# Order of the two ScalarE exponentials (decay factors and growth factors) that open each DeltaNet chunk inversion, with the stage numbering they signal

A Trainium2 kernel in raw Bass, reviewed for correctness before it was run.

## The reference

~~~python
import math
import jax, jax.numpy as jnp
from jax import lax
import numpy as np
D_MODEL = 1024
BATCH = 1
SEQ = 256
DEPTH = 2
GRID_W = 64
CTX_LEN = 256
EPS = 1e-6
N_MOD = 9
DN_HEADS = 4
DN_HEAD_DIM = 128
DN_WIDTH = DN_HEADS * DN_HEAD_DIM
CONV_WIDTH = 3
DN_CHUNK = 64
DIFF_HEADS = 4
DIFF_QK_DIM = 64
DIFF_V_DIM = 2 * DIFF_QK_DIM
DIFF_WIDTH = DIFF_HEADS * DIFF_V_DIM
Q_BLOCK = 128
ROPE_BASE = 10000.0
RET_HEADS = 8
RET_KEY_DIM = D_MODEL // RET_HEADS
RET_VALUE_DIM = 2 * RET_KEY_DIM
RET_V_WIDTH = RET_HEADS * RET_VALUE_DIM
RET_CHUNK = 64
D_FF = 2816
N_AB_LAYERS = (DEPTH + 1) // 2
N_RET_LAYERS = DEPTH // 2
AB_SIZES = [DN_WIDTH] * 4 + [2 * DN_HEADS] * 2 + [DIFF_WIDTH] * 3
AB_IN = sum(AB_SIZES)
RET_SIZES = [RET_HEADS * RET_KEY_DIM] * 2 + [RET_V_WIDTH] * 2
RET_IN = sum(RET_SIZES)
kernel_name = "hybrid_deltanet_diffattn_retention_macaron_dit"
F32 = jnp.float32
def rms_norm(x, w=None):
    xf = x.astype(F32)
    y = xf * lax.rsqrt(jnp.mean(xf * xf, axis=-1, keepdims=True) + EPS)
    if w is not None:
        y = y * w.astype(F32)
    return y.astype(x.dtype)
def l2norm(t):
    return t * lax.rsqrt(jnp.sum(t * t, axis=-1, keepdims=True) + EPS)
def split_cols(p, sizes):
    return jnp.split(p, [int(s) for s in np.cumsum(sizes)[:-1]], axis=-1)
def to_heads(t, n):
    B, L, _ = t.shape
    return t.reshape(B, L, n, -1).transpose(0, 2, 1, 3)
def ada_in(x, g, m, s):
    return rms_norm(x, g) * (1 + m[:, 3 * s + 1][:, None, :]) + m[:, 3 * s][:, None, :]
def ada_gate(m, s):
    return m[:, 3 * s + 2][:, None, :]
def swiglu(h, w_in, w_out):
    g, u = jnp.split(h @ w_in, 2, axis=-1)
    return (jax.nn.silu(g) * u) @ w_out
def rotate_half(x):
    x1, x2 = jnp.split(x, 2, axis=-1)
    return jnp.concatenate([-x2, x1], axis=-1)
def rope(x, ang):
    cos = jnp.concatenate([jnp.cos(ang)] * 2, axis=-1)
    sin = jnp.concatenate([jnp.sin(ang)] * 2, axis=-1)
    return x * cos + rotate_half(x) * sin
def axial_angles(L):
    rows = L // GRID_W
    r, cidx = jnp.meshgrid(jnp.arange(rows), jnp.arange(GRID_W), indexing='ij')
    axis_dim = DIFF_QK_DIM // 2
    inv = ROPE_BASE ** (-jnp.arange(0, axis_dim, 2, dtype=F32) / axis_dim)
    return (r.reshape(-1).astype(F32)[:, None] * inv, cidx.reshape(-1).astype(F32)[:, None] * inv)
def axial_rope(x, ang_r, ang_c):
    xr, xc = jnp.split(x, 2, axis=-1)
    return jnp.concatenate([rope(xr, ang_r), rope(xc, ang_c)], axis=-1)
def short_conv(u, w):
    k = w.shape[0]
    return lax.conv_general_dilated(u, w.astype(u.dtype)[:, None, :], window_strides=(1,),
                                    padding=[(k // 2, k // 2)],
                                    dimension_numbers=('NWC', 'WIO', 'NWC'),
                                    feature_group_count=u.shape[-1])
def two_pass(fn, ctx_seqs, lat_seqs, S0):
    outs_c, outs_l = [], []
    for d in range(2):
        f = (lambda t: jnp.flip(t, 2)) if d == 1 else (lambda t: t)
        oc, S = fn(d, [f(t) for t in ctx_seqs], S0)
        ol, _ = fn(d, [f(t) for t in lat_seqs], S)
        outs_c.append(f(oc))
        outs_l.append(f(ol))
    return outs_c[0] + outs_c[1], outs_l[0] + outs_l[1]
def gated_delta_chunked(q, k, v, log_a, beta, S0):
    B, H, L, _ = q.shape
    dv = v.shape[-1]
    C = DN_CHUNK
    n = L // C
    q, k, v = (t.reshape(B, H, n, C, t.shape[-1]) for t in (q, k, v))
    log_a, beta = (t.reshape(B, H, n, C) for t in (log_a, beta))
    g = jnp.cumsum(log_a, axis=-1)
    tril = jnp.tril(jnp.ones((C, C), bool))
    strict = jnp.tril(jnp.ones((C, C), bool), -1)
    gamma = jnp.exp(jnp.where(tril, g[..., :, None] - g[..., None, :], -jnp.inf))
    kb = k * beta[..., None]
    lower = jnp.where(strict, jnp.einsum('bhnid,bhnjd->bhnij', kb, k) * gamma, 0.0)
    tmat = lower + jnp.eye(C, dtype=lower.dtype)
    solve = lambda rhs: lax.linalg.triangular_solve(tmat, rhs, left_side=True, lower=True,
                                                    unit_diagonal=True)
    u = solve(v * beta[..., None])
    w = solve(kb * jnp.exp(g)[..., None])
    qk = jnp.einsum('bhnid,bhnjd->bhnij', q, k) * gamma
    def step(S, inp):
        q_i, k_i, u_i, w_i, g_i, qk_i = inp
        v_new = u_i - jnp.einsum('bhcd,bhde->bhce', w_i, S)
        o = (jnp.einsum('bhcd,bhde->bhce', q_i * jnp.exp(g_i)[..., None], S)
             + jnp.einsum('bhij,bhje->bhie', qk_i, v_new))
        g_last = g_i[..., -1:]
        S = (S * jnp.exp(g_last)[..., None]
             + jnp.einsum('bhcd,bhce->bhde', k_i * jnp.exp(g_last - g_i)[..., None], v_new))
        return S, o
    xs = tuple(jnp.moveaxis(t, 2, 0) for t in (q, k, u, w, g, qk))
    S, o = lax.scan(step, S0, xs)
    return jnp.moveaxis(o, 0, 2).reshape(B, H, L, dv), S
def retention_chunked(q, k, v, log_gamma, S0):
    B, H, L, _ = q.shape
    dv = v.shape[-1]
    C = RET_CHUNK
    n = L // C
    q, k, v = (t.reshape(B, H, n, C, t.shape[-1]) for t in (q, k, v))
    pos = jnp.arange(C, dtype=F32)
    lg = log_gamma[:, None]
    tril = jnp.tril(jnp.ones((C, C), bool))
    dec = jnp.exp(jnp.where(tril, (pos[:, None] - pos[None, :]) * lg[:, :, None], -jnp.inf))
    o_inner = jnp.einsum('bhnij,bhnje->bhnie',
                         jnp.einsum('bhnid,bhnjd->bhnij', q, k) * dec[:, None], v)
    q_dec = jnp.exp(lg * (pos + 1))[:, :, None]
    k_dec = jnp.exp(lg * (C - 1 - pos))[:, :, None]
    c_dec = jnp.exp(log_gamma * C)[:, None, None]
    def step(S, inp):
        q_i, k_i, v_i, o_i = inp
        o = o_i + jnp.einsum('bhcd,bhde->bhce', q_i, S) * q_dec
        S = S * c_dec + jnp.einsum('bhcd,bhce->bhde', k_i * k_dec, v_i)
        return S, o
    xs = tuple(jnp.moveaxis(t, 2, 0) for t in (q, k, v, o_inner))
    S, o = lax.scan(step, S0, xs)
    return jnp.moveaxis(o, 0, 2).reshape(B, H, L, dv), S
def diff_attend(q, k, v, lam_full):
    s = jnp.einsum('bhmqd,bhmkd->bhmqk', q, k) * DIFF_QK_DIM ** -0.5
    p = jax.nn.softmax(s, axis=-1)
    return jnp.einsum('bhqk,bhkd->bhqd', p[:, :, 0] - lam_full * p[:, :, 1], v)
def ab_mixer(hc, hl, w_in, conv_w, A_log, dt_bias, dn_norm_w, lam, subln_w, w_out,
             layer_idx, with_ctx_out):
    pc = split_cols(hc @ w_in, AB_SIZES)
    pl = split_cols(hl @ w_in, AB_SIZES)
    B, L, _ = hl.shape
    A_log = A_log.astype(F32)
    dt_bias = dt_bias.astype(F32)
    def dn_seqs(p):
        q, k, v, _, a, b = p[:6]
        qkv = jax.nn.silu(short_conv(jnp.concatenate([q, k, v], axis=-1), conv_w)).astype(F32)
        q, k, v = (to_heads(t, DN_HEADS) for t in jnp.split(qkv, 3, axis=-1))
        q = l2norm(q) * DN_HEAD_DIM ** -0.5
        k = l2norm(k)
        Bs, Ls, _ = a.shape
        a = a.astype(F32).reshape(Bs, Ls, 2, DN_HEADS)
        b = b.astype(F32).reshape(Bs, Ls, 2, DN_HEADS)
        log_a = (-jnp.exp(A_log) * jax.nn.softplus(a + dt_bias)).transpose(0, 3, 1, 2)
        beta = jax.nn.sigmoid(b).transpose(0, 3, 1, 2)
        return [q, k, v, log_a, beta]
    S0 = jnp.zeros((B, DN_HEADS, DN_HEAD_DIM, DN_HEAD_DIM), F32)
    dn_fn = lambda d, s, S: gated_delta_chunked(s[0], s[1], s[2], s[3][..., d], s[4][..., d], S)
    dn_c, dn_l = two_pass(dn_fn, dn_seqs(pc), dn_seqs(pl), S0)
    def dn_merge(o, z):
        Bs, H, Ls, dv = o.shape
        y = rms_norm(o.transpose(0, 2, 1, 3), dn_norm_w) * jax.nn.silu(z.astype(F32)).reshape(Bs, Ls, H, dv)
        return y.reshape(Bs, Ls, H * dv)
    lambda_init = 0.8 - 0.6 * math.exp(-0.3 * layer_idx)
    lamf = lam.astype(F32)
    lam_full = jnp.exp(jnp.sum(lamf[0] * lamf[1])) - jnp.exp(jnp.sum(lamf[2] * lamf[3])) + lambda_init
    def diff_qkv(p):
        q, k, v = p[6:]
        Bs, Ls, _ = q.shape
        q, k = (t.astype(F32).reshape(Bs, Ls, DIFF_HEADS, 2, DIFF_QK_DIM).transpose(0, 2, 3, 1, 4)
                for t in (q, k))
        return q, k, to_heads(v, DIFF_HEADS).astype(F32)
    def diff_merge(o):
        Bs, H, Ls, dv = o.shape
        return (rms_norm(o, subln_w) * (1 - lambda_init)).transpose(0, 2, 1, 3).reshape(Bs, Ls, H * dv)
    qc, kc, vc = diff_qkv(pc)
    ql, kl, vl = diff_qkv(pl)
    ang_r, ang_c = axial_angles(L)
    ql, kl = axial_rope(ql, ang_r, ang_c), axial_rope(kl, ang_r, ang_c)
    k_all = jnp.concatenate([kc, kl], axis=3)
    v_all = jnp.concatenate([vc, vl], axis=2)
    nb = L // Q_BLOCK
    qb = jnp.moveaxis(ql.reshape(B, DIFF_HEADS, 2, nb, Q_BLOCK, DIFF_QK_DIM), 3, 0)
    ol = lax.map(lambda qi: diff_attend(qi, k_all, v_all, lam_full), qb)
    ol = jnp.moveaxis(ol, 0, 2).reshape(B, DIFF_HEADS, L, DIFF_V_DIM)
    y_l = jnp.concatenate([dn_merge(dn_l, pl[3]), diff_merge(ol)], axis=-1).astype(hl.dtype) @ w_out
    if not with_ctx_out:
        return None, y_l
    oc = diff_attend(qc, kc, vc, lam_full)
    y_c = jnp.concatenate([dn_merge(dn_c, pc[3]), diff_merge(oc)], axis=-1).astype(hc.dtype) @ w_out
    return y_c, y_l
def ret_mixer(hc, hl, w_in, decay_logit, w_out, with_ctx_out):
    def stream(h, rotate):
        q, k, v, g = split_cols(h @ w_in, RET_SIZES)
        q, k, v = (to_heads(t, RET_HEADS).astype(F32) for t in (q, k, v))
        if rotate:
            inv = ROPE_BASE ** (-jnp.linspace(0.0, 1.0, RET_KEY_DIM // 2, dtype=F32))
            ang = jnp.arange(h.shape[1], dtype=F32)[:, None] * inv
            q, k = rope(q, ang), rope(k, ang)
        return [q, k * RET_KEY_DIM ** -0.5, v], g
    sc, gc = stream(hc, False)
    sl, gl = stream(hl, True)
    log_gamma = jax.nn.log_sigmoid(decay_logit.astype(F32))
    S0 = jnp.zeros((hl.shape[0], RET_HEADS, RET_KEY_DIM, RET_VALUE_DIM), F32)
    ret_fn = lambda d, s, S: retention_chunked(s[0], s[1], s[2], log_gamma[d], S)
    oc, ol = two_pass(ret_fn, sc, sl, S0)
    def merge(o, g, dtype):
        Bs, H, Ls, dv = o.shape
        y = rms_norm(o.transpose(0, 2, 1, 3)).reshape(Bs, Ls, H * dv) * jax.nn.silu(g.astype(F32))
        return y.astype(dtype) @ w_out
    y_l = merge(ol, gl, hl.dtype)
    if not with_ctx_out:
        return None, y_l
    return merge(oc, gc, hc.dtype), y_l
def setup_inputs(seed: int = 0) -> dict:
    key = jax.random.key(seed)
    ks = jax.random.split(key, 24)
    nrm = lambda k, shape, s: jax.random.normal(k, shape, F32) * s
    x = nrm(ks[0], (BATCH, SEQ, D_MODEL), 1.0)
    c = nrm(ks[1], (BATCH, D_MODEL), 1.0)
    ctx = nrm(ks[2], (BATCH, CTX_LEN, D_MODEL), 1.0)
    c_ctx = nrm(ks[3], (D_MODEL,), 1.0)
    ada_w = nrm(ks[4], (DEPTH, D_MODEL, N_MOD * D_MODEL), D_MODEL ** -0.5)
    ada_b = nrm(ks[5], (DEPTH, N_MOD * D_MODEL), 0.01)
    norm_w = 1.0 + nrm(ks[6], (DEPTH, 3, D_MODEL), 0.02)
    final_norm_w = 1.0 + nrm(ks[7], (D_MODEL,), 0.02)
    ffn_w_in = nrm(ks[8], (DEPTH, 2, D_MODEL, 2 * D_FF), D_MODEL ** -0.5)
    ffn_w_out = nrm(ks[9], (DEPTH, 2, D_FF, D_MODEL), D_FF ** -0.5)
    ab_w_in = nrm(ks[10], (N_AB_LAYERS, D_MODEL, AB_IN), D_MODEL ** -0.5)
    ab_conv_w = nrm(ks[11], (N_AB_LAYERS, CONV_WIDTH, 3 * DN_WIDTH), CONV_WIDTH ** -0.5)
    dn_A_log = jnp.log(jax.random.uniform(ks[12], (N_AB_LAYERS, 2, DN_HEADS), F32, 1.0, 16.0))
    dt = jnp.exp(jax.random.uniform(ks[13], (N_AB_LAYERS, 2, DN_HEADS), F32,
                                    math.log(1e-3), math.log(1e-1)))
    dn_dt_bias = dt + jnp.log(-jnp.expm1(-dt))
    dn_norm_w = 1.0 + nrm(ks[14], (N_AB_LAYERS, DN_HEAD_DIM), 0.02)
    diff_lambda = nrm(ks[15], (N_AB_LAYERS, 4, DIFF_QK_DIM), 0.1)
    diff_subln_w = 1.0 + nrm(ks[16], (N_AB_LAYERS, DIFF_V_DIM), 0.02)
    ab_w_out = nrm(ks[17], (N_AB_LAYERS, DN_WIDTH + DIFF_WIDTH, D_MODEL), (DN_WIDTH + DIFF_WIDTH) ** -0.5)
    ret_w_in = nrm(ks[18], (N_RET_LAYERS, D_MODEL, RET_IN), D_MODEL ** -0.5)
    base_logit = jnp.asarray(np.log(2.0 ** (5.0 + np.arange(RET_HEADS)) - 1.0).astype(np.float32))
    ret_decay_logit = base_logit + nrm(ks[19], (N_RET_LAYERS, 2, RET_HEADS), 0.1)
    ret_w_out = nrm(ks[20], (N_RET_LAYERS, RET_V_WIDTH, D_MODEL), RET_V_WIDTH ** -0.5)
    return {"x": x, "c": c, "ctx": ctx, "c_ctx": c_ctx, "ada_w": ada_w, "ada_b": ada_b,
            "norm_w": norm_w, "final_norm_w": final_norm_w, "ffn_w_in": ffn_w_in,
            "ffn_w_out": ffn_w_out, "ab_w_in": ab_w_in, "ab_conv_w": ab_conv_w,
            "dn_A_log": dn_A_log, "dn_dt_bias": dn_dt_bias, "dn_norm_w": dn_norm_w,
            "diff_lambda": diff_lambda, "diff_subln_w": diff_subln_w, "ab_w_out": ab_w_out,
            "ret_w_in": ret_w_in, "ret_decay_logit": ret_decay_logit, "ret_w_out": ret_w_out}
def reference(x, c, ctx, c_ctx, ada_w, ada_b, norm_w, final_norm_w, ffn_w_in, ffn_w_out,
              ab_w_in, ab_conv_w, dn_A_log, dn_dt_bias, dn_norm_w, diff_lambda, diff_subln_w,
              ab_w_out, ret_w_in, ret_decay_logit, ret_w_out):
    xc = ctx
    s_lat = jax.nn.silu(c)
    s_ctx = jax.nn.silu(c_ctx)[None]
    for l in range(DEPTH):
        last = l == DEPTH - 1
        m_lat = (s_lat @ ada_w[l] + ada_b[l]).reshape(-1, N_MOD, D_MODEL)
        m_ctx = (s_ctx @ ada_w[l] + ada_b[l]).reshape(1, N_MOD, D_MODEL)
        x = x + 0.5 * ada_gate(m_lat, 0) * swiglu(ada_in(x, norm_w[l, 0], m_lat, 0), ffn_w_in[l, 0], ffn_w_out[l, 0])
        xc = xc + 0.5 * ada_gate(m_ctx, 0) * swiglu(ada_in(xc, norm_w[l, 0], m_ctx, 0), ffn_w_in[l, 0], ffn_w_out[l, 0])
        hl = ada_in(x, norm_w[l, 1], m_lat, 1)
        hc = ada_in(xc, norm_w[l, 1], m_ctx, 1)
        i = l // 2
        if l % 2 == 0:
            yc, yl = ab_mixer(hc, hl, ab_w_in[i], ab_conv_w[i], dn_A_log[i], dn_dt_bias[i],
                              dn_norm_w[i], diff_lambda[i], diff_subln_w[i], ab_w_out[i],
                              l, not last)
        else:
            yc, yl = ret_mixer(hc, hl, ret_w_in[i], ret_decay_logit[i], ret_w_out[i], not last)
        x = x + ada_gate(m_lat, 1) * yl
        x = x + 0.5 * ada_gate(m_lat, 2) * swiglu(ada_in(x, norm_w[l, 2], m_lat, 2), ffn_w_in[l, 1], ffn_w_out[l, 1])
        if not last:
            xc = xc + ada_gate(m_ctx, 1) * yc
            xc = xc + 0.5 * ada_gate(m_ctx, 2) * swiglu(ada_in(xc, norm_w[l, 2], m_ctx, 2), ffn_w_in[l, 1], ffn_w_out[l, 1])
    return rms_norm(x, final_norm_w)
_drawn_inputs = setup_inputs
def setup_inputs(seed=0):
    import zlib
    import numpy as np
    out = dict(_drawn_inputs(seed))
    spreads = {}
    factors = {}
    for name, (base, spread) in spreads.items():
        noise = np.random.default_rng([zlib.crc32(name.encode()), seed]).standard_normal(out[name].shape)
        drawn = base * np.exp(spread * noise) if base else spread * noise
        out[name] = __import__('jax').numpy.asarray(drawn.astype(out[name].dtype))
    for name, factor in factors.items():
        out[name] = (out[name] * factor).astype(out[name].dtype)
    return out
~~~

## The kernel before

This version failed with a data race:

~~~text
PsumBankConflict: PSUM bank conflict (core 0): DVE READ(ps) and the earlier Activation READ(ps) both use PSUM bank 0, partitions 0-31, and nothing orders them: the earlier instruction is Activation instruction #279 and engine DVE is only synchronized with Activation instructions through #277. Two engines may not access one 2048-byte PSUM bank within the same 32-partition quadrant at the same time, reads included and whether or not their bytes overlap (here partitions 0-127 on Activation and 0-127 on DVE): the bank is one single-ported RAM per partition and the hardware does not arbitrate. On trn2 the NEFF runs to completion and NRT reports TRAINIUM_NC_ERROR_TYPE_PSUM_COLLISION (NRT_EXEC_COMPLETED_WITH_ERR, code 1004), a colliding read can return corrupted data and a colliding Activation or DVE write is mostly dropped; measured for every pairing of a PE write, an Activation read or write and a DVE read or write in one block, clean across quadrants and across banks. Order the two with a semaphore wait, or put them on different banks. (neuron-cc's scheduler fences such pairs, in a pass concourse does not run; Tile serializes the accesses to each PSUM bank.)
Prior Instruction I-1771 : ACT Activation wait:S[dn_products0]>=1 out=[dt.float32@grown0_91_set:[[1024, 128], [1, 1024]]] in=[dt.float32@ps_set:[[4096, 128], [1, 1024]], 0, 1, 0] func=ActivationFunctionType.Exp  update:S[dn_scalar0]++1
[cut]
~~~

Parts that the change does not touch are left out, as marked.

~~~python
import math
import numpy as np
import concourse.bass as bass
from concourse import mybir
F32 = mybir.dt.float32
F32R = mybir.dt.float32r
BF16 = mybir.dt.bfloat16
ALU = mybir.AluOpType
ACT = mybir.ActivationFunctionType
AX = mybir.AxisListType
P = 128
D = 1024
KD = D // P
SEQ = 256
T = 2 * SEQ
NT = T // P
FF = 2816
NF = FF // P
FA, FB = 12, 10
DNH, DFH, RH = 4, 4, 8
EPS = 1e-6
LAMBDA_INIT = 0.8 - 0.6 * math.exp(0.0)
NADA = 2 * 9 * KD
CTX, LAT = slice(0, SEQ), slice(SEQ, T)
NEG = -1.0e30
LEVELS = 7
C_ID, C_ONE, C_TRIF, C_TRIB, C_CUTF, C_CUTB, C_ROTD, C_ROTR = range(8)
C_COSD, C_SIND = 8 * P, 8 * P + SEQ
NCONST = 8 * P + 2 * SEQ
def constants():
# ... lines 31 to 53 left out
    const = np.concatenate([np.asarray(b, f32) for b in blocks] + [np.cos(ang), np.sin(ang)], axis=1)
    levels = np.zeros((LEVELS, P, P), f32)
    for s in range(LEVELS):
        b = 1 << s
        m = ((n // (2 * b)) == (j // (2 * b))) & ((n // b) % 2 == 1) & ((j // b) % 2 == 0)
        levels[s] = m | m.T
    levels = np.ascontiguousarray(levels.transpose(1, 0, 2).reshape(P, LEVELS * P))
    ii = np.arange(SEQ)[None, :].astype(f32)
    jj = np.arange(SEQ)[:, None].astype(f32)
# ... lines 63 to 68 left out
class Tally:
# ... lines 70 to 80 left out
    def leave(self, rounds):
        assert self.n - self.at == self.k, (self.n, self.at, self.k)
        self.n = self.at + rounds * self.k
        self.i = self.k = 0
def stages(names):
    return {name: n + 1 for n, name in enumerate(names)}
def build(nc, a):
    sems = {}
    def sem(name):
        if name not in sems:
            sems[name] = nc.alloc_semaphore(name)
# ... lines 92 to 132 left out
    KB = 1024
# ... lines 134 to 139 left out
    dn_sq, _ = put("dn_sq", [P, 2, DNH, T], at=at_r + 48 * KB)
    decay, coup, cut, xb, nrm, trn, turned, k_decay, eg, q_eg = ([None, None] for _ in range(10))
    state, v_new, resid = ([None, None] for _ in range(3))
    spots = [at_r + (48 + 2 * i) * KB for i in range(8)] + [at_h + 2 * KB * i for i in range(12)]
    for c in range(2):
# ... lines 145 to 152 left out
        turned[c], _ = put(f"turned{c}", [P, DNH, P], at=s0[9])
        eg[c], _ = put(f"grown{c}", [P, 2, DNH, P], at=at_ring + (0, 16)[c] * KB + 4 * KB)
        q_eg[c], _ = put(f"q_grown{c}", [P, 2, DNH, P], at=(at_sil, at_prod)[c])
    for d in range(2):
        state[d], _ = put(f"state{d}", [P, DNH, P], at=at_ring - 16 * KB + (4 + 2 * d) * KB)
        v_new[d], _ = put(f"v_new{d}", [P, DNH, P], at=at_ring - 8 * KB + (4 + 2 * d) * KB)
        resid[d], _ = put(f"resid{d}", [P, DNH, P], at=at_ring + 8 * KB + (4 + 2 * d) * KB)
    levels, _ = put("levels", [P, LEVELS * P], at=at_r + 64 * KB)
    g_sums, _ = put("g_sums", [P, 3, 32], at=at_r + 68 * KB)
    g_rest, _ = put("g_rest", [P, 2, 32], at=at_r + 68 * KB + 512)
# ... lines 163 to 180 left out
    ps = nc.alloc_psum_tensor("ps", [P, 8, 512], F32)
    NRM = 4
# ... lines 183 to 218 left out
    R = {r[0]: r for r in runs}
    STEPS = sum(r[2] for r in runs)
    ELEMS = [r[3] for r in runs for _ in range(r[2])]
# ... lines 222 to 272 left out
    RESIDENT = 9
    ADA_SHIFT = KD
    ADA_START = 2 * KD
# ... lines 276 to 316 left out
    ADA_BEFORE_DN = ADA_START + 60 + 2
# ... lines 318 to 411 left out
    ALL = slice(0, T)
# ... lines 413 to 562 left out
    BOTH = ((0, CTX), (1, LAT))
    ONLY = ((1, LAT),)
# ... lines 565 to 737 left out
    S_AB = R["ab"][1]
    S_Z_END = R["about"][1]
# ... lines 740 to 777 left out
    def act_softplus(act, n, use):
        act.wait_ge(abs_ready, use)
        act.activation(G_EXP[:, 0:n], G_ABS[:, 0:n], ACT.Exp, scale=-1.0).then_inc(exp_ready, 1)
    rot_done, rope_done = sem("rot_done"), sem("rope_done")
    dv_turned, dv_done = sem("dv_turned"), sem("dv_done")
# ... lines 783 to 786 left out
    ATTN = [(h, qt, SEQ if qt < 2 else T) for h in range(DFH) for qt in range(NT)]
    S_DIFF_END = R["conv"][1]
    DV_BANKS = (4, 5, 6, 4)
# ... lines 790 to 840 left out
    def act_diff(act):
        act.wait_ge(lam_sum, 1)
        act.activation(attn_s[:, 2:4], attn_s[:, 0:2], ACT.Exp).then_inc(lam_exp, 1)
        for t in range(NT):
            act.wait_ge(dv_turned, t + 1)
            act.activation(df_v[:, t].rearrange("p h d -> p (h d)"), ps[:, DV_BANKS[t], :], ACT.Copy) \
               .then_inc(dv_done, 1)
        for n in range(len(ATTN) + 2):
            if n < len(ATTN):
# ... lines 850 to 853 left out
                for m in range(2):
                    last = act.activation(at_probs[n % 2][:, m, 0:nk], ps[:, 2 * (n % 2) + m, 0:nk], ACT.Exp,
                                          bias=st[:, 2 + m:3 + m], scale=0.125, accum_out=st[:, 4 + m:5 + m])
                last.then_inc(probs_done, 1)
# ... lines 858 to 953 left out
            for side, (dst, src, tap) in enumerate(((slice(1, SEQ), slice(0, SEQ - 1), 0), (slice(0, SEQ - 1), slice(1, SEQ), 2))):
                for u in range(2):
                    out = prod[:, u, :].rearrange("p (a t) -> p a t", a=2)[:, :, dst]
                    tap_w = conv_w[:, bass.ds(2 * r + u, 1), tap:tap + 1].rearrange("p a b -> p (a b)")
                    last = dve.scalar_tensor_tensor(
                        out=out, in0=ps[:, 2 * slot + u, :].rearrange("p (a t) -> p a t", a=2)[:, :, src],
                        scalar=tap_w, in1=out, op0=ALU.mult, op1=ALU.add)
                if side == 0:
                    order_v.inc(last)
                    order_v.wait_by(dve)
            last.then_inc(acc_free, 1)
            if ahead:
                split_lo(dve, s + 2, slot, ahead)
        walk(dve, "conv", body, tallies=((order_v, 2),))
        def z_body(s, slot, r, ahead):
            dve.wait_ge(step_done, s + 1)
            dve.wait_ge(conv_out, 6 + r)
            dve.tensor_copy(prod[:], ps[:, 2 * slot:2 * slot + 2, :]).then_inc(acc_free, 1)
            split_lo(dve, s + 2, slot, ahead)
            if r == 0:
                dve.wait_ge(qk_rooted, 1)
                dve.reciprocal(qk_inv[:], qk_root[:]).then_inc(qk_inverse, 1)
                dve.wait_ge(qk_inverse, 1)
                order_v.inc(dve.tensor_scalar(qk_inv[:, 0], qk_inv[:, 0], P ** -0.5, None, ALU.mult))
                order_v.wait_by(dve)
        walk(dve, "z", z_body)
    def pe_ab16(pe):
        pe_ready(pe, S_AB)
        products(pe, ps[:, 2 * (S_AB % 2), :], S_AB % 2, 0, KD, lambda k: h_hi[:, k, :], lambda k: h_lo[:, k, :]) \
            .then_inc(step_done, 1)
    def pe_turn_ab16(pe):
        pe.wait_ge(acc_free, S_AB + 3)
        for t in range(NT):
            mm = pe.transpose(ps[:, 7, t * P:(t + 1) * P], sil[:, 1, t * P:(t + 1) * P], ident)
        mm.then_inc(ab_turned, 1)
    def dve_ab16(dve):
        dve.wait_ge(step_done, S_AB + 1)
        dve.tensor_copy(sil[:, 1], ps[:, 2 * (S_AB % 2), :]).then_inc(acc_free, 1)
        split_lo(dve, S_AB + 2, S_AB % 2, ELEMS[S_AB + 2])
    def dve_place_ab16(dve):
        dve.wait_ge(ab_turned, 1)
        dve.tensor_copy(ab_raw[:], ps[:, 7, :].rearrange("p (t n) -> p t n", t=NT)[:, :, 0:16]).then_inc(ab_placed, 1)
    def act_gate_exps(act):
        act_softplus(act, 32, 1)
        act.wait_ge(ab_placed, 1)
        act.activation(ab_tok, gate_in[:, 0, :], ACT.Exp)
        act.activation(g_tmp.rearrange("p (t n) -> p t n", t=NT), ab_raw[:, :, 8:16], ACT.Exp, scale=-1.0) \
           .then_inc(gate_exp, 1)
    def dve_gates(dve):
        dve.wait_ge(ab_placed, 1)
        y = G_Y.rearrange("p (t n) -> p t n", t=NT)
        order_v.inc(dve.tensor_tensor(y, ab_raw[:, :, 0:8], gate_in[:, 1, :].rearrange("p (t n) -> p t n", t=NT), ALU.add))
        order_v.wait_by(dve)
        dve_softplus(dve, G_Y, G_OUT, 32, 1)
        dve.wait_ge(gate_exp, 1)
        dve.scalar_tensor_tensor(out=log_decay, in0=G_OUT, scalar=-1.0, in1=ab_tok, op0=ALU.mult, op1=ALU.mult)
        order_v.inc(dve.tensor_scalar(g_tmp, g_tmp, 1.0, None, ALU.add))
        order_v.wait_by(dve)
        dve.reciprocal(beta, g_tmp).then_inc(gates_ready, 1)
    df_squared, df_summed, df_rooted, df_scaled = (sem(f"df_{n}") for n in ("squared", "summed", "rooted", "scaled"))
    df_turned, df_placed = sem("df_turned"), sem("df_placed")
    df_stat = [small[:, 64 + 16 * n:80 + 16 * n] for n in range(3)]
    df_heads = df_o[:].rearrange("p t h d -> p (t h) d")
    def act_df_norm(act):
        act.wait_ge(attn_out, len(ATTN))
        act.wait_ge(mixed_done, len(ATTN))
        act.activation(df_sq[:], df_heads, ACT.Square).then_inc(df_squared, 1)
        act.wait_ge(df_summed, 1)
        act.activation(df_stat[1], df_stat[0], ACT.Sqrt, bias=vecs[:, 2:3], scale=1.0 / P).then_inc(df_rooted, 1)
    def dve_df_norm(dve):
        dve.wait_ge(df_squared, 1)
        dve.tensor_reduce(df_stat[0], df_sq[:], AX.X, ALU.add).then_inc(df_summed, 1)
        dve.wait_ge(df_rooted, 1)
        order_v.inc(dve.reciprocal(df_stat[2], df_stat[1]))
        order_v.wait_by(dve)
        dve.tensor_tensor(df_heads, df_heads, spread(df_stat[2], P), ALU.mult).then_inc(df_scaled, 1)
    def pe_turn_df(pe):
        pe.wait_ge(df_scaled, 1)
        for t in range(NT):
            if t >= 2:
                pe.wait_ge(df_placed, t - 1)
            else:
                pe.wait_ge(qk_rooted, 1)
            for h in range(DFH):
                mm = pe.transpose(ps[:, (7, 4)[t % 2], h * P:(h + 1) * P], df_o[:, t, h, :], ident)
            mm.then_inc(df_turned, 1)
    def act_turn_df(act):
        for t in range(NT):
            act.wait_ge(df_turned, t + 1)
            act.activation(y_df[:, :, t * P:(t + 1) * P], ps[:, (7, 4)[t % 2], :].rearrange("p (h d) -> p h d", h=4),
                           ACT.Copy, scale=vecs[:, 1:2]).then_inc(df_placed, 1)
    def pe_qk_sums(pe):
        pe.wait_ge(qk_squared, 1)
        for w in range(2):
            for t in range(NT):
                for h in range(DNH):
                    col = 16 * w + 4 * t + h
                    mm = pe.matmul(ps[:, NRM, col:col + 1], dn_sq[:, w, h, t * P:(t + 1) * P], ones[:, 0:1],
                                   start=col == 0, stop=True, skip_group_check=True)
        mm.then_inc(qk_summed, 1)
    def pe_turn_kv(pe):
        pe.wait_ge(acc_free, S_Z_END + 2)
        pe.wait_ge(qk_inverse, 1)
        for t in range(NT):
            tt = slice(t * P, (t + 1) * P)
            if t >= 2:
                pe.wait_ge(k_tok_done, t - 1)
                pe.wait_ge(v_tok_done, t - 1)
            for h in range(DNH):
                mm = pe.transpose(ps[:, t % 2, h * P:(h + 1) * P], dn[:, 1, h, tt], ident)
            mm.then_inc(k_turned, 1)
            for h in range(DNH):
                mm = pe.transpose(ps[:, 2 + t % 2, h * P:(h + 1) * P], dn[:, 2, h, tt], ident)
            mm.then_inc(v_turned_dn, 1)
            if t:
                pe_turn_back(pe, t - 1)
        pe_turn_back(pe, NT - 1)
    def pe_turn_back(pe, t):
        pe.wait_ge(k_tok_done, t + 1)
        if t >= 2:
            pe.wait_ge(k_feat_done, t - 1)
        for h in range(DNH):
            mm = pe.transpose(ps[:, 5 + t % 2, h * P:(h + 1) * P], k_tok[:, t, h, :], ident)
        mm.then_inc(k_back, 1)
    def act_turn_kv(act):
        act_turn_df(act)
        act.dma_start(levels[:], a["levels"]).then_inc(levels_ready, 16)
        for t in range(NT + 1):
            if t < NT:
                act.wait_ge(v_turned_dn, t + 1)
                act.activation(v_tok[:, t].rearrange("p h d -> p (h d)"), ps[:, 2 + t % 2, :], ACT.Copy) \
                   .then_inc(v_tok_done, 1)
            if t:
                act.wait_ge(k_back, t)
                act.activation(dn[:, 1, :, (t - 1) * P:t * P],
                               ps[:, 6 - t % 2, :].rearrange("p (h d) -> p h d", h=4), ACT.Copy).then_inc(k_feat_done, 1)
        act.wait_ge(acc_free, S_Z_END + 2)
        act_silu_z(act, 1)
    def dve_turn_kv(dve):
        for t in range(NT):
            dve.wait_ge(k_turned, t + 1)
            dve.tensor_tensor(k_tok[:, t], ps[:, t % 2, :].rearrange("p (h d) -> p h d", h=4),
                              spread(qk_inv[:, 1, t, :], P), ALU.mult).then_inc(k_tok_done, 1)
    INV_PE = stages(["G", "KK", "QK", "X0"] + [f"{n}{l}" for l in range(1, LEVELS - 1) for n in "XCT"]
                    + [f"X{LEVELS - 1}", f"T{LEVELS - 1}"])
    INV_ACT = stages(["EG", "DEC", "FILL"] + [f"{n}{l}" for l in range(1, LEVELS) for n in "QX"])
    INV_DVE = stages(["ARG", "SYS", "M0", "N0", "T0", "M1"]
                     + ["M2", "N1", "T1", "GRAM", "M3", "N2", "T2", "QE", "M4", "N3", "T3", "KE",
                        "M5", "N4", "T4", "M6", "N5", "T5", "T6", "KD"])
    RUNS = [(s, b) for s in range(2) for b in range(2)]
    def first(s, b):
        return s == 0 and b == 0
    def last(s, b):
        return s == 1 and b == 1
    ST_PE = stages([f"{n}{s}{b}" for s, b in RUNS for n in ("KS", "V", "O", "S")
                    if not (n == "KS" and first(s, b)) and not (n == "S" and last(s, b))])
    ST_DVE = stages([f"{n}{s}{b}" for s, b in RUNS for n in ("R", "VN", "OUT", "ST")
                     if not (n == "R" and first(s, b)) and not (n == "ST" and last(s, b))
                     and not (n == "OUT" and b == 0)])
    iv_pe, iv_act, iv_dve = ([sem(f"dn_{n}{c}") for c in range(2)] for n in ("products", "scalar", "vector"))
    st_pe, st_act, st_dve = ([sem(f"dn_scan_{n}{d}") for d in range(2)] for n in ("products", "scalar", "vector"))
    g_summed, g_read, g_ready, g_grown = (sem(f"dn_g_{n}") for n in ("summed", "read", "ready", "grown"))
    CUTS, TRIS = (C_CUTF, C_CUTB), (C_TRIF, C_TRIB)
    def inv(eng, which, table, c, s, stage):
        eng.wait_ge(which[c], s * len(table) + table[stage])
    def scan(eng, which, table, d, stage):
        eng.wait_ge(which[d], table[stage])
    def chunk(d, s, b):
        return 2 * s + (b if d == 0 else 1 - b)
    def heads(buf):
        return buf[:].rearrange("p h d -> p (h d)")
    def crossed(buf, l, h=None, other=False):
        ap, w = buf[:], 1 << l
        dims = [[P, DNH], [2, P // 2]] if l == 0 else [[2 * w, (DNH if h is None else 1) * P // (2 * w)]]
        dims = [list(ap.ap[0])] + dims + [[DNH * P + (-w if other else w), 2]] + ([[1, w]] if l else [])
        return bass.AP(ap.tensor, (w if other else 0) + (0 if h is None else P * h), dims)
    def parted(ap, l):
        if l == 0:
            return ap.rearrange("p (h m s) -> p h m s", h=DNH, s=2)
        return ap.rearrange("p (m s r) -> p m s r", s=2, r=1 << l)
    ident_parted = bass.AP(const[:].tensor, C_ID * P, [list(const[:].ap[0]), [0, DNH], [2, P // 2], [1, 2]])
    ident_other = bass.AP(const[:].tensor, C_ID * P + 1, [list(const[:].ap[0]), [0, DNH], [2, P // 2], [-1, 2]])
    def bank(n, d):
        return ps[:, 4 * d + n, :]
    def bank4(n, d):
        return bank(n, d).rearrange("p (h d) -> p h d", h=4)
    def both(ap):
        return ap.unsqueeze(1).to_broadcast([P, 2, DNH, P])
    def gate4(buf, tt, d):
        return buf[:, tt * 8 + 4 * d:tt * 8 + 4 * d + 4]
    def gate8(buf, tt):
        return buf[:, tt * 8:tt * 8 + 8].rearrange("p (d h) -> p d h", d=2).unsqueeze(3).to_broadcast([P, 2, DNH, P])
    def pe_deltanet(pe):
        pe.wait_ge(df_placed, NT)
        pe.wait_ge(gates_ready, 1)
        for n, m in enumerate((C_TRIF, C_TRIB, C_ONE)):
            mm = pe.matmul(ps[:, 7, n * 32:(n + 1) * 32], c_(m), log_decay, start=True, stop=True)
        mm.then_inc(g_summed, 1)
        pe.wait_ge(qk_inverse, 1)
        pe.wait_ge(k_feat_done, NT)
        pe.wait_ge(k_tok_done, NT)
        pe.wait_ge(v_tok_done, NT)
        for s in range(2):
            pe_invert(pe, s)
            for b in range(2):
                pe_scan(pe, s, b)
    def pe_invert(pe, s):
        for c in range(2):
            tt = 2 * s + c
            if s == 1:
                for d in range(2):
                    scan(pe, st_dve, ST_DVE, d, "OUT01")
                    scan(pe, st_dve, ST_DVE, d, "ST01")
            for d in range(2):
                for h in range(DNH):
                    col = tt * 8 + 4 * d + h
                    mm = pe.matmul(bank(d, c)[:, h * P:(h + 1) * P], log_decay[:, col:col + 1].to_broadcast([P, P]),
                                   c_(TRIS[d]), start=True, stop=True)
            mm.then_inc(iv_pe[c], 1)
            k = [dn[:, 1, h, tt * P:(tt + 1) * P] for h in range(DNH)]
            for h in range(DNH):
                mm = pe.matmul(bank(2, c)[:, h * P:(h + 1) * P], k[h], k[h], start=True, stop=True)
            mm.then_inc(iv_pe[c], 1)
            if c == 1 and s == 0:
                pe.wait_ge(g_read, 1)
            for h in range(DNH):
                mm = pe.matmul(bank(3, c)[:, h * P:(h + 1) * P], k[h], dn[:, 0, h, tt * P:(tt + 1) * P],
                               start=True, stop=True)
            mm.then_inc(iv_pe[c], 1)
        for c in range(2):
            inv(pe, iv_act, INV_ACT, c, s, "EG")
            inv(pe, iv_dve, INV_DVE, c, s, "M0")
            for h in range(DNH):
                mm = pe.transpose(bank(0, c)[:, h * P:(h + 1) * P], cut[c][:, h, :], ident)
            mm.then_inc(iv_pe[c], 1)
        for l in range(1, LEVELS):
            for c in range(2):
                inv(pe, iv_act, INV_ACT, c, s, "FILL")
                inv(pe, iv_dve, INV_DVE, c, s, f"N{l - 1}")
                inv(pe, iv_dve, INV_DVE, c, s, f"M{l}")
                for h in range(DNH):
                    mm = pe.matmul(bank(0, c)[:, h * P:(h + 1) * P], cut[c][:, h, :], crossed(nrm[c], l, h),
                                   start=True, stop=True)
                mm.then_inc(iv_pe[c], 1)
            for c in range(2):
                inv(pe, iv_act, INV_ACT, c, s, f"X{l}")
                if l < LEVELS - 1:
                    for h in range(DNH):
                        mm = pe.matmul(bank(1, c)[:, h * P:(h + 1) * P], turned[c][:, h, :], xb[c][:, h, :],
                                       start=True, stop=True)
                    mm.then_inc(iv_pe[c], 1)
                for h in range(DNH):
                    mm = pe.matmul(bank(2, c)[:, h * P:(h + 1) * P], xb[c][:, h, :], turned[c][:, h, :],
                                   start=True, stop=True)
                mm.then_inc(iv_pe[c], 1)
    def pe_scan(pe, s, b):
        step = f"{s}{b}"
        before = f"{(2 * s + b - 1) // 2}{(b + 1) % 2}"
        if b == 0:
            for c in range(2):
                inv(pe, iv_dve, INV_DVE, c, s, "T6")
        if not first(s, b):
            for d in range(2):
                c = chunk(d, s, b) % 2
                scan(pe, st_dve, ST_DVE, d, "ST" + before)
                inv(pe, iv_dve, INV_DVE, c, s, "KE")
                for h in range(DNH):
                    mm = pe.matmul(bank(0, d)[:, h * P:(h + 1) * P], eg[c][:, d, h, :], state[d][:, h, :],
                                   start=True, stop=True)
                mm.then_inc(st_pe[d], 1)
            for d in range(2):
                c = chunk(d, s, b) % 2
                if b == 1:
                    scan(pe, st_act, ST_ACT, d, f"OUT{s}0")
                else:
                    scan(pe, st_dve, ST_DVE, d, "OUT" + before)
                for h in range(DNH):
                    pe.matmul(bank(2, d)[:, h * P:(h + 1) * P], q_eg[c][:, d, h, :], state[d][:, h, :],
                              start=h == 0, stop=False, skip_group_check=True)
        for d in range(2):
            tt = chunk(d, s, b)
            if not first(s, b):
                scan(pe, st_dve, ST_DVE, d, "R" + step)
            for h in range(DNH):
                r = v_tok[:, tt, h, :] if first(s, b) else resid[d][:, h, :]
                mm = pe.matmul(bank(1, d)[:, h * P:(h + 1) * P], trn[tt % 2][:, 1 - d, h, :], r, start=True, stop=True)
            mm.then_inc(st_pe[d], 1)
        for d in range(2):
            c = chunk(d, s, b) % 2
            scan(pe, st_dve, ST_DVE, d, "VN" + step)
            for h in range(DNH):
                mm = pe.matmul(bank(2, d)[:, h * P:(h + 1) * P], decay[c][:, d, h, :], v_new[d][:, h, :],
                               start=first(s, b), stop=True, skip_group_check=True)
            mm.then_inc(st_pe[d], 1)
            if not last(s, b):
                inv(pe, iv_dve, INV_DVE, c, s, "KD")
                for h in range(DNH):
                    mm = pe.matmul(bank(3, d)[:, h * P:(h + 1) * P], k_decay[c][:, d, h, :], v_new[d][:, h, :],
                                   start=True, stop=True)
                mm.then_inc(st_pe[d], 1)
    ST_ACT = stages(["OUT00", "OUT10"])
    def act_deltanet(act):
        act.wait_ge(g_ready, 1)
        act.activation(g_exps[:], g_rest[:], ACT.Exp).then_inc(g_grown, 1)
        for s in range(2):
            for c in range(2):
                if s == 1:
                    for d in range(2):
                        scan(act, st_pe, ST_PE, d, "S01")
                inv(act, iv_pe, INV_PE, c, s, "G")
                act.activation(eg[c][:].rearrange("p d h n -> p (d h n)"),
                               ps[:, 4 * c:4 * c + 2, :].rearrange("p b n -> p (b n)"), ACT.Exp).then_inc(iv_act[c], 1)
            for c in range(2):
                inv(act, iv_dve, INV_DVE, c, s, "ARG")
                flat = decay[c][:].rearrange("p d h n -> p (d h n)")
                act.activation(flat, flat, ACT.Exp).then_inc(iv_act[c], 1)
            for c in range(2):
                act.activation(crossed(nrm[c], 0, other=True), ident_other, ACT.Copy)
                act.activation(crossed(trn[c], 0, other=True), ident_other, ACT.Copy).then_inc(iv_act[c], 1)
            for l in range(1, LEVELS):
                for c in range(2):
                    inv(act, iv_dve, INV_DVE, c, s, f"T{l - 1}")
                    if l == 1:
                        inv(act, iv_act, INV_ACT, c, s, "FILL")
                    act.activation(parted(heads(turned[c]), l), crossed(trn[c], l), ACT.Copy).then_inc(iv_act[c], 1)
                for c in range(2):
                    inv(act, iv_pe, INV_PE, c, s, f"X{l}")
                    act.activation(heads(xb[c]), bank(0, c), ACT.Copy).then_inc(iv_act[c], 1)
            for d in range(2):
                scan(act, st_pe, ST_PE, d, f"O{s}0")
                act.activation(dn_o[:, chunk(d, s, 0)].rearrange("p h d -> p (h d)"), bank(2, d), ACT.Copy) \
                   .then_inc(st_act[d], 1)
    def dve_deltanet(dve):
        dve.wait_ge(levels_ready, 16)
        dve.wait_ge(g_summed, 1)
        dve.tensor_copy(g_sums[:], ps[:, 7, 0:96].rearrange("p (w n) -> p w n", w=3)).then_inc(g_read, 1)
        dve.wait_ge(g_read, 1)
        for d in range(2):
            rest, g, total = (ap.rearrange("p (t d h) -> p t d h", t=NT, d=2)[:, :, d, :]
                              for ap in (g_rest[:, 0], g_sums[:, d], g_sums[:, 2]))
            dve.tensor_tensor(rest, total, g, ALU.subtract)
        dve.tensor_copy(g_rest[:, 1], g_sums[:, 2]).then_inc(g_ready, 1)
        dve.wait_ge(conv_out, 8)
        for s in range(2):
            dve_invert(dve, s)
            for b in range(2):
                dve_scan(dve, s, b)
    def dve_invert(dve, s):
        def mask(c, l):
            dve.tensor_tensor(cut[c][:], coup[c][:], over(levels[:, l * P:(l + 1) * P], 4), ALU.mult) \
               .then_inc(iv_dve[c], 1)
        for c in range(2):
            inv(dve, iv_pe, INV_PE, c, s, "G")
            for d in range(2):
                for h in range(DNH):
                    col = (2 * s + c) * 8 + 4 * d + h
                    op = dve.scalar_tensor_tensor(out=decay[c][:, d, h, :], in0=bank4(d, c)[:, h, :],
                                                  scalar=g_sums[:, d, col:col + 1], in1=c_(CUTS[d]),
                                                  op0=ALU.subtract, op1=ALU.min)
            op.then_inc(iv_dve[c], 1)
        for c in range(2):
            tt = 2 * s + c
            inv(dve, iv_act, INV_ACT, c, s, "DEC")
            order_v.inc(dve.tensor_tensor(coup[c][:], decay[c][:, 1], spread(gate4(beta, tt, 1), P), ALU.mult))
            order_v.wait_by(dve)
            for h in range(DNH):
                op = dve.scalar_tensor_tensor(out=coup[c][:, h, :], in0=decay[c][:, 0, h, :],
                                              scalar=gate4(beta, tt, 0)[:, h:h + 1], in1=coup[c][:, h, :],
                                              op0=ALU.mult, op1=ALU.add)
            order_v.inc(op)
            order_v.wait_by(dve)
            inv(dve, iv_pe, INV_PE, c, s, "KK")
            dve.tensor_tensor(coup[c][:], coup[c][:], bank4(2, c), ALU.mult).then_inc(iv_dve[c], 1)
            inv(dve, iv_dve, INV_DVE, c, s, "SYS")
            mask(c, 0)
        for c in range(2):
            inv(dve, iv_pe, INV_PE, c, s, "X0")
            dve.tensor_tensor(crossed(nrm[c], 0), ident_parted, parted(bank(0, c), 0), ALU.subtract).then_inc(iv_dve[c], 1)
            inv(dve, iv_dve, INV_DVE, c, s, "M0")
            dve.tensor_tensor(crossed(trn[c], 0), ident_parted, parted(heads(cut[c]), 0), ALU.subtract) \
               .then_inc(iv_dve[c], 1)
            mask(c, 1)
        for l in range(1, LEVELS - 1):
            for c in range(2):
                inv(dve, iv_pe, INV_PE, c, s, f"X{l}")
                mask(c, l + 1)
            for c in range(2):
                tt = 2 * s + c
                inv(dve, iv_pe, INV_PE, c, s, f"C{l}")
                if l > 1:
                    inv(dve, iv_dve, INV_DVE, c, s, f"N{l - 1}")
                else:
                    inv(dve, iv_act, INV_ACT, c, s, "FILL")
                    inv(dve, iv_dve, INV_DVE, c, s, "T0")
                part = crossed(nrm[c], l)
                dve.tensor_tensor(part, part, parted(bank(1, c), l), ALU.subtract).then_inc(iv_dve[c], 1)
                inv(dve, iv_pe, INV_PE, c, s, f"T{l}")
                part = crossed(trn[c], l)
                dve.tensor_tensor(part, part, parted(bank(2, c), l), ALU.subtract).then_inc(iv_dve[c], 1)
                if l == 1:
                    inv(dve, iv_pe, INV_PE, c, s, "QK")
                    dve.tensor_tensor(decay[c][:].rearrange("p d h n -> p d (h n)"),
                                      decay[c][:].rearrange("p d h n -> p d (h n)"),
                                      bank(3, c).unsqueeze(1).to_broadcast([P, 2, DNH * P]), ALU.mult) \
                       .then_inc(iv_dve[c], 1)
                if l == 2:
                    inv(dve, iv_act, INV_ACT, c, s, "EG")
                    dve.tensor_tensor(q_eg[c][:], both(dn[:, 0, :, tt * P:(tt + 1) * P]), eg[c][:], ALU.mult) \
                       .then_inc(iv_dve[c], 1)
                if l == 3:
                    dve.tensor_tensor(eg[c][:], both(dn[:, 1, :, tt * P:(tt + 1) * P]), eg[c][:], ALU.mult) \
                       .then_inc(iv_dve[c], 1)
        for c in range(2):
            inv(dve, iv_pe, INV_PE, c, s, "T6")
            part = crossed(trn[c], LEVELS - 1)
            dve.tensor_tensor(part, part, parted(bank(2, c), LEVELS - 1), ALU.subtract).then_inc(iv_dve[c], 1)
        dve.wait_ge(g_grown, 1)
        for c in range(2):
            tt = 2 * s + c
            dve.tensor_tensor(k_decay[c][:], both(k_tok[:, tt]), gate8(g_exps[:, 0], tt), ALU.mult).then_inc(iv_dve[c], 1)
    def dve_scan(dve, s, b):
        step = f"{s}{b}"
        if not first(s, b):
            for d in range(2):
                scan(dve, st_pe, ST_PE, d, "KS" + step)
                dve.tensor_tensor(resid[d][:], v_tok[:, chunk(d, s, b)], bank4(0, d), ALU.subtract).then_inc(st_dve[d], 1)
        for d in range(2):
            scan(dve, st_pe, ST_PE, d, "V" + step)
            dve.tensor_tensor(v_new[d][:], bank4(1, d), spread(gate4(beta, chunk(d, s, b), d), P), ALU.mult) \
               .then_inc(st_dve[d], 1)
        for d in range(2):
            tt = chunk(d, s, b)
            if b == 1:
                scan(dve, st_pe, ST_PE, d, "O" + step)
                scan(dve, st_act, ST_ACT, 1 - d, f"OUT{s}0")
                dve.tensor_tensor(dn_o[:, tt], dn_o[:, tt], bank4(2, d), ALU.add).then_inc(st_dve[d], 1)
            if not last(s, b):
                scan(dve, st_pe, ST_PE, d, "S" + step)
                if first(s, b):
                    dve.tensor_copy(state[d][:], bank4(3, d)).then_inc(st_dve[d], 1)
                else:
                    for h in range(DNH):
                        op = dve.scalar_tensor_tensor(out=state[d][:, h, :], in0=state[d][:, h, :],
                                                      scalar=gate4(g_exps[:, 1], tt, d)[:, h:h + 1],
                                                      in1=bank4(3, d)[:, h, :], op0=ALU.mult, op1=ALU.add)
                    op.then_inc(st_dve[d], 1)
    o_squared, o_summed, o_rooted, o_scaled = (sem(f"dn_out_{n}") for n in ("squared", "summed", "rooted", "scaled"))
    o_turned, o_gated = sem("dn_out_turned"), sem("dn_out_gated")
    y_hi_done, y_lo_done = sem("y_hi_done"), sem("y_lo_done")
    o_heads = dn_o[:].rearrange("p t h d -> p (t h) d")
    o_stat = [small[:, 112 + 16 * n:128 + 16 * n] for n in range(3)]
    q_scale = qk_inv[:, 0].rearrange("p t h -> p (t h)")
    def deltanet_done(eng):
        for d in range(2):
            eng.wait_ge(st_dve[d], len(ST_DVE))
            eng.wait_ge(st_act[d], len(ST_ACT))
    def y_chunk(c):
        return y_df[:, c, :] if c < DFH else y_dn[:, c - DFH, :]
    def act_merge(act):
        act.activation(warm_root[:], vecs[:, 2:3], ACT.Sqrt).then_inc(warmed, 1)
        deltanet_done(act)
        def split(c):
# ... lines 1416 to 1524 left out
    LEAD, LAG = 1, 2
# ... lines 1526 to 1537 left out
    S_RG = R["retg"][1]
    COS_R, SIN_R = rc[:, 10 * SEQ:11 * SEQ], rc[:, 11 * SEQ:12 * SEQ]
# ... lines 1540 to 1605 left out
    def act_ret(act):
# ... lines 1607 to 1629 left out
        def body(h, b, has):
            if has(1):
# ... lines 1632 to 1634 left out
                dec, back = r_decay[1 - b], r_back[1 - b]
                act.activation(dec[:, 512:1024], rc[:, 0:512], ACT.Exp, scale=lf)
                act.activation(back[:, 512:1024], rc[:, 0:512], ACT.Exp, scale=lb).then_inc(r_exps, 1)
                act.activation(dec[:, 0:512], rc[:, 1536:2048], ACT.Exp, scale=lf)
                act.activation(back[:, 0:512], rc[:, 2048:2560], ACT.Exp, scale=lb).then_inc(r_exps, 1)
            if has(-2):
                act.wait_ge(r_gated, h - 1)
# ... lines 1642 to 1759 left out
def lay_out(x, c, ctx, c_ctx, ada_w, ada_b, norm_w, final_norm_w, ffn_w_in, ffn_w_out, ab_w_in, ab_conv_w,
# ... lines 1761 to 1770 left out
    return {
# ... lines 1772 to 1787 left out
        "a_log": np.tile(dn_A_log.reshape(1, 8), (1, NT)), "dt_bias": np.tile(dn_dt_bias.reshape(1, 8), (1, NT)),
# ... lines 1789 to 1791 left out
def kernel(**inputs):
# ... lines 1793 to 1797 left out
    for name, v in arrays.items():
        aps[name] = nc.dram_tensor(f"in_{name}", v.shape, mybir.dt.from_np(v.dtype), kind="ExternalInput").ap()
    aps["out"] = nc.dram_tensor("out_y", (P, KD, SEQ), F32, kind="ExternalOutput").ap()
# ... lines 1801 to 1805 left out
~~~

## The change

Each chunk's cumulative log decays land in two PSUM banks. VectorE turns them into pairwise decay arguments, and ScalarE exponentiates them into growth factors. The change makes ScalarE wait until VectorE has finished reading those banks, then take the decay exponential first and the growth exponential second, per chunk. `INV_ACT` is renumbered so that `DEC` precedes `EG`, and VectorE can start on the coupling matrix as soon as the decay factors are ready.

~~~diff
--- before.py
+++ after.py
@@ -1095,9 +1095,9 @@
             dve.tensor_tensor(k_tok[:, t], ps[:, t % 2, :].rearrange("p (h d) -> p h d", h=4),
                               spread(qk_inv[:, 1, t, :], P), ALU.mult).then_inc(k_tok_done, 1)
     INV_PE = stages(["G", "KK", "QK", "X0"] + [f"{n}{l}" for l in range(1, LEVELS - 1) for n in "XCT"]
                     + [f"X{LEVELS - 1}", f"T{LEVELS - 1}"])
-    INV_ACT = stages(["EG", "DEC", "FILL"] + [f"{n}{l}" for l in range(1, LEVELS) for n in "QX"])
+    INV_ACT = stages(["DEC", "EG", "FILL"] + [f"{n}{l}" for l in range(1, LEVELS) for n in "QX"])
     INV_DVE = stages(["ARG", "SYS", "M0", "N0", "T0", "M1"]
                      + ["M2", "N1", "T1", "GRAM", "M3", "N2", "T2", "QE", "M4", "N3", "T3", "KE",
                         "M5", "N4", "T4", "M6", "N5", "T5", "T6", "KD"])
     RUNS = [(s, b) for s in range(2) for b in range(2)]
@@ -1259,15 +1259,13 @@
             for c in range(2):
                 if s == 1:
                     for d in range(2):
                         scan(act, st_pe, ST_PE, d, "S01")
-                inv(act, iv_pe, INV_PE, c, s, "G")
-                act.activation(eg[c][:].rearrange("p d h n -> p (d h n)"),
-                               ps[:, 4 * c:4 * c + 2, :].rearrange("p b n -> p (b n)"), ACT.Exp).then_inc(iv_act[c], 1)
-            for c in range(2):
                 inv(act, iv_dve, INV_DVE, c, s, "ARG")
                 flat = decay[c][:].rearrange("p d h n -> p (d h n)")
                 act.activation(flat, flat, ACT.Exp).then_inc(iv_act[c], 1)
+                act.activation(eg[c][:].rearrange("p d h n -> p (d h n)"),
+                               ps[:, 4 * c:4 * c + 2, :].rearrange("p b n -> p (b n)"), ACT.Exp).then_inc(iv_act[c], 1)
             for c in range(2):
                 act.activation(crossed(nrm[c], 0, other=True), ident_other, ACT.Copy)
                 act.activation(crossed(trn[c], 0, other=True), ident_other, ACT.Copy).then_inc(iv_act[c], 1)
             for l in range(1, LEVELS):
~~~

## The check

The check is the build for the chip, then a run in the instruction-level simulator with its race detector on. The run must end, and the outputs must be finite and agree with the reference within bounds. The ways it can end:

A. it passes
B. a data race: two accesses to the same memory (SBUF, PSUM or DRAM) that nothing orders, a PSUM bank conflict among them
C. a semaphore race: a wait that different increments can meet, or an increment or clear that is not ordered with a wait and can change what the wait sees
D. deadlock or hang: instructions wait on each other for ever, whether the build finds the cycle, the simulator stops, or the run times out
E. NaN or inf turns up in an output or on the way
F. wrong values: finite, but they differ from the reference by more than the check allows
G. a read of memory that was never written or still holds another tile's data, or an access out of bounds
H. the build refuses the kernel: no space, an operand or instruction that the hardware rules do not allow, or a check of the builder such as low-precision accumulation
I. the chip stops the program with an error

## The review, before the run

**Banks 4c and 4c+1, the ones that collided.**
- PE writes them at stage `G`. VectorE reads them in the eight `scalar_tensor_tensor` ops of `ARG`, the last of which increments `iv_dve[c]`.
- ScalarE now runs `inv(act, iv_dve, INV_DVE, c, s, "ARG")` before both activations, so its read of `ps[:, 4 * c:4 * c + 2, :]` follows VectorE's reads. The dropped `G` wait is covered, because VectorE waited on `G` before `ARG`.
- Next write to bank 4c: PE's X0 transpose waits `inv(pe, iv_act, INV_ACT, c, s, "EG")`, now value 2. VectorE reads bank 4c again only after `X0`.
- Next write to bank 4c+1 is `C1`, later on PE.

**What VectorE may do after `DEC` while `EG` still runs.** Its wait is now value 1 and no longer implies `EG`.
- It writes `coup` and `cut`, and reads bank 4c+2 for `SYS`. ScalarE is on 4c and 4c+1, so no bank is shared.
- While ScalarE reads banks 0 and 1 for c=0, VectorE may read 4 and 5 for `ARG` of c=1.
- `eg` is read by `QE`, which waits on `EG` itself. `KE` overwrites it later on the same engine.

**Counts.**
- `INV_ACT`: 3+12=15 names. Increments per stream and c: DEC, EG, FILL, then six Q and six X, 15 in the new order.
- `INV_PE`: 21 names, 4+6+5+6 increments.
- `INV_DVE`: 26 names, 3+3+15+3+1+1 increments.
- `ST_PE` 14, `ST_DVE` 12 and `ST_ACT` 2 match their loops.
- Each of these semaphores is incremented by one engine only, in order, so no wait can be met by a foreign increment.

**Deadlock.** PE issues G, KK and QK for both c without needing anything from ScalarE's inversion stages. VectorE does ARG0 and ARG1 before waiting on DEC0. ScalarE's wait on ARG1 before the fills therefore closes no cycle. For s=1, PE waits on `OUT01` and `ST01`, and ScalarE waits on `S01`; all three come from finished work.

**Reuse at s=1.**
- `decay`: VectorE waited on `S01` for both d, after the `O01` matmuls that read it.
- `eg`, `nrm`, `trn`: ScalarE waits on `S01` for both directions, after KS01 and V01.
- `q_eg`, `k_decay`, `cut`, `resid`, `v_new`, `state`: each rewrite follows a VectorE wait on the PE stage that last read it.

**Other PSUM pairs.**
- Bank 4c: `X{l}` waits on `N{l-1}`; ScalarE's previous read was awaited before C or T.
- Bank 4c+2: T2 follows VectorE's T1 read through ScalarE's Q2 and X2.
- `OUT00` reads banks 2 and 6. PE waits on `st_act` before writing them again.
- Bank 7: PE's QK for c=1 waits on `g_read`.

**Interleaved fill.** ScalarE's `FILL` and VectorE's `N0`/`T0` write one tile with no order between them. At l=0 `crossed` takes even columns of part 0 and odd columns of part 1. With `other` it takes offset 1 and step 511, the complement. No byte is shared, and later readers wait for both.

**Values.**
- The growth input is the broadcast cumulative decay, still intact in PSUM because nothing writes it before `EG`. `DEC` changes only the SBUF copy.
- The column-scaled beta form, with `v_new` multiplied by beta afterwards, agrees with the reference solve.
- The exponents are non-positive sums or capped at the cut, so they do not overflow.
- In O, only h=0 of the `q_eg` matmuls starts the bank. The PSUM page's `has_written` rule makes the later heads overwrite and the decay matmuls accumulate.

**Least trusted.** The output merge and retention code is largely left out, and the earlier run stopped before reaching it. The overlay of `eg[1]` on the weight ring also cannot be closed from the visible lines, though the change only makes its writer later.

Chances: A 74%, B 11%, C 2%, D 3%, E 1%, F 6%, G 2%, H 1%, I 0%.

Forecast: A

## The result

The version failed with a data race.

~~~text
RaceCondition: Single-core race (core 0)
WRITE(cut0_88) without proper synchronization with prior op READ(cut0_88) which is DVE instruction #534, but this WRITE is only synchronized with DVE instructions through #531.
Prior Instruction I-5013 : DVE TensorTensor wait:S[dn_vector0]>=3 out=[dt.float32@inv_t0_86_set:[[1024, 128], [2, 256], [513, 2]]] in=[dt.float32@const_63_set:[[1536, 128], [0, 4], [1, 128]], dt.float32@cut0_88_set:[[512, 128], [1, 512]]] op=AluOpType.subtract  update:S[dn_vector0]++1
Current Instruction I-5014 : DVE TensorTensor out=[dt.float32@cut0_88_set:[[512, 128], [1, 512]]] in=[dt.float32@coup0_87_set:[[512, 128], [1, 512]], dt.float32@levels_109_set+128:[[896, 128], [0, 4], [1, 128]]] op=AluOpType.mult  update:S[dn_vector0]++1
~~~

## The repair

A later version passed the same check. Against the failing version:

~~~diff
--- before.py
+++ after.py
@@ -1324,18 +1324,20 @@
             dve.tensor_tensor(coup[c][:], coup[c][:], bank4(2, c), ALU.mult).then_inc(iv_dve[c], 1)
             inv(dve, iv_dve, INV_DVE, c, s, "SYS")
             mask(c, 0)
         for c in range(2):
             inv(dve, iv_pe, INV_PE, c, s, "X0")
             dve.tensor_tensor(crossed(nrm[c], 0), ident_parted, parted(bank(0, c), 0), ALU.subtract).then_inc(iv_dve[c], 1)
             inv(dve, iv_dve, INV_DVE, c, s, "M0")
             dve.tensor_tensor(crossed(trn[c], 0), ident_parted, parted(heads(cut[c]), 0), ALU.subtract) \
                .then_inc(iv_dve[c], 1)
+        for c in range(2):
+            inv(dve, iv_dve, INV_DVE, c, s, "T0")
             mask(c, 1)
         for l in range(1, LEVELS - 1):
             for c in range(2):
                 inv(dve, iv_pe, INV_PE, c, s, f"X{l}")
                 mask(c, l + 1)
             for c in range(2):
                 tt = 2 * s + c
                 inv(dve, iv_pe, INV_PE, c, s, f"C{l}")
                 if l > 1:
@@ -1353,18 +1355,19 @@
                     dve.tensor_tensor(decay[c][:].rearrange("p d h n -> p d (h n)"),
                                       decay[c][:].rearrange("p d h n -> p d (h n)"),
                                       bank(3, c).unsqueeze(1).to_broadcast([P, 2, DNH * P]), ALU.mult) \
                        .then_inc(iv_dve[c], 1)
                 if l == 2:
                     inv(dve, iv_act, INV_ACT, c, s, "EG")
                     dve.tensor_tensor(q_eg[c][:], both(dn[:, 0, :, tt * P:(tt + 1) * P]), eg[c][:], ALU.mult) \
                        .then_inc(iv_dve[c], 1)
                 if l == 3:
+                    inv(dve, iv_dve, INV_DVE, c, s, "QE")
                     dve.tensor_tensor(eg[c][:], both(dn[:, 1, :, tt * P:(tt + 1) * P]), eg[c][:], ALU.mult) \
                        .then_inc(iv_dve[c], 1)
         for c in range(2):
             inv(dve, iv_pe, INV_PE, c, s, "T6")
             part = crossed(trn[c], LEVELS - 1)
             dve.tensor_tensor(part, part, parted(bank(2, c), LEVELS - 1), ALU.subtract).then_inc(iv_dve[c], 1)
         dve.wait_ge(g_grown, 1)
         for c in range(2):
             tt = 2 * s + c
~~~

## Which parts matter

Each of these was run through the same check:

- only the part of the repair at lines 1333 to 1333 (from `mask(c, 1)`) of the failing version: passed the check
- only the part of the repair at lines 1362 to 1362 (from `dve.tensor_tensor(eg[c][:], both(dn[:, 1, :, tt * P:(tt + 1) * P]), eg`) of the failing version: failed with a data race, as before

## Why

The race lies between two consecutive VectorE instructions in `dve_invert`, in the loop that follows `X0`:

`inv(dve, iv_dve, INV_DVE, c, s, "M0")`
`dve.tensor_tensor(crossed(trn[c], 0), ident_parted, parted(heads(cut[c]), 0), ALU.subtract)`
`mask(c, 1)`

The middle op is stage `T0` and reads `cut[c]`. The last is stage `M1` and overwrites all of `cut[c]` with `coup[c]` times level 1. Both run on VectorE, and no wait stands between them.

The tool text identifies the trip. `INV_DVE` numbers ARG 1, SYS 2, M0 3, N0 4, T0 5, M1 6. The prior instruction waits for `S[dn_vector0]>=3`, so it is `T0` with c=0 and s=0; at s=1 the value would be 26+3. The current instruction reads `levels_109_set+128`, columns 128 onward, so it is `mask(0, 1)`. It carries no wait.

The "through #531" also fits. Counting VectorE instructions back from `T0` at #534 gives:
- `N0` of c=0 at #533;
- `mask(1, 0)` at #532;
- the `SYS` multiply of c=1 at #531.

The newest VectorE work that VectorE had waited for was `SYS` of c=1, awaited before `mask(1, 0)`. The later waits, on `X0` of c=0 and on `M0` of c=0, reach only older VectorE work. Nothing awaited #534.

Neither line was touched by the change. The changed part did its work: the bank conflict is no longer the first failure, and with the `mask(c, 1)` repair alone the whole check passes. The earlier run had stopped at an earlier stage, where VectorE reads `ps` beside ScalarE's growth exponential, so it never reported this pair.

The first part of the repair moves `mask(c, 1)` into its own loop and puts `inv(dve, iv_dve, INV_DVE, c, s, "T0")` before it. The write now follows the completion of the read, so this is a real ordering and not a silenced check. Run alone, it passes. Within that part the wait is what orders the pair. The separate loop puts other work between `T0` of c=0 and its wait, and keeps each chunk's stage order. The wait alone, placed before `mask(c, 1)` in the old loop, is not run.

The second part, `inv(dve, iv_dve, INV_DVE, c, s, "QE")` before the in-place multiply of `eg[c]`, has nothing to do with this failure. Alone it fails as before, and without it the check passes. It guards the same kind of pair: `QE` reads `eg[c]` and `KE` writes it.

For c=0 the printed code already orders that pair. PE's `X3` of c=1 waits for `N2` of c=1, which VectorE issues after `QE` of c=0, and VectorE then waits for PE's later `C3`. No such chain is apparent for c=1, and the evidence does not settle why the detector accepts it.

## On a chip

Nothing shown settles harm on a chip. The Trainium skill's page "VectorE: DVE Perf Modes" measures stale data for an unsynchronised read after a write between consecutive VectorE ops, but not this case, a write after a read. The race report is the detector's, and no chip run is shown.

## The review in hindsight

The review's one line on rewrites of `cut` stands under "Reuse at s=1": "`q_eg`, `k_decay`, `cut`, `resid`, `v_new`, `state`: each rewrite follows a VectorE wait on the PE stage that last read it." That holds for `cut` from one inversion to the next, but at `M1` the last reader is not PE. PE's `X0` transpose reads it, but so does VectorE's own `T0`, one instruction before the rewrite. The line grouped six buffers and considered rewrites at s=1, so the rewrites within one inversion were never taken one by one.

Another gap shows in "`KE` overwrites it later on the same engine", which takes program order on VectorE as an ordering.

In several places the kernel does not rely on that, at least for a read of what VectorE has just written. It writes `inv(dve, iv_dve, INV_DVE, c, s, "SYS")` before `mask(c, 0)`, the `M0` wait before `T0`, and `order_v.wait_by(dve)` between dependent ops. Listing the accesses to `cut[c]` in order gives M0 write, X0 read, T0 read, M1 write. The last step has no wait, which is visible without a run.

The analysis of the changed lines held: the `ARG` wait does order ScalarE's bank reads, and the stage counts are right. Letter B received 11%, and the place named as least trusted was elsewhere.

## What to carry to other kernels

When a fix clears the first race reported, the code after that point may never have been checked, so review it as new. For every rewrite of a scratch buffer, list all its readers since the last write, those on the writing engine included, and find the wait that covers each. In a raw kernel that places its own semaphores, this check can report two adjacent VectorE ops as a race although program order separates them, even when the second only overwrites what the first read.
